# A change to a kernel

A Trainium2 kernel in raw Bass. Each change is traced through the code before it is run; then its result is given, and at the end why.

## The inputs

From the reference program:

~~~python
D_MODEL = 1024
BATCH = 1
SEQ = 256
DEPTH = 2
HEAD_DIM = 64
N_SB = 6
N_DSA = 6
N_IDX = 8
IDX_DIM = 64
TOPK_MAX = 256
N_HG = 4
HG_DK = 128
HG_DV = 64
D_FF = 4 * D_MODEL
ROPE_THETA = 500000.0
ROT_DIM = HEAD_DIM // 4
Q_BLOCK = 128
HG_CHUNK = 64
EPS = 1e-6
F_MIN = 1e-12
NEG = -1e30
W_SB = N_SB * HEAD_DIM
W_DSA = N_DSA * HEAD_DIM
W_HF = N_HG * HG_DK
W_HV = N_HG * HG_DV
IDX_SCALE = (IDX_DIM * N_IDX) ** -0.5
SPLITS = (W_SB, W_SB, W_SB,
          W_DSA, HEAD_DIM, HEAD_DIM,
          N_IDX * IDX_DIM, IDX_DIM, N_IDX,
          W_HF, W_HF, W_HV, W_HV,
          D_MODEL, D_MODEL, D_MODEL)
D_IN = sum(SPLITS)
N_MIXERS = 2
N_HY_LAYERS = (DEPTH + 1) // 2
N_AT_LAYERS = DEPTH // 2
D_MIX = D_MODEL
MEM_LEN = 256
MEM_HEADS = 4
D_MEM = MEM_HEADS * HEAD_DIM
D_MAIN = D_MIX - D_MEM
N_Q_HEADS = D_MAIN // HEAD_DIM
N_KV_HEADS = 4
GQA_GROUP = N_Q_HEADS // N_KV_HEADS
GRID_W = 64
ROPE_THETA_2 = 10000.0
ROPE_AXIS_DIM = HEAD_DIM // 2
HY_ORDER = 2
HY_SHORT = 3
def setup_inputs(seed=0):
    out = dict(first_inputs(seed))
    for name, value in second_inputs(seed + 1).items():
        if name != "x":
            out[name + "_2"] = value
    return out
def setup_inputs(seed=0):
    import zlib
    import numpy as np
    out = dict(_drawn_inputs(seed))
    spreads = {}
    factors = {'qn_dsa': 8.0,
     'kn_dsa': 8.0,
     'hgrn_lb': 3.936,
     'hgrn_onorm': 5.246,
     'ffn_norm_g_2': 3.47,
     'mem_norm_g_2': 8.0,
     'final_norm_g_2': 2.868,
     'hy_filt_b1_2': 5.543,
     'hy_filt_b2_2': 7.032,
     'hy_filt_freq_2': 8.0,
     'at_q_norm_g_2': 8.0,
     'at_k_norm_g_2': 8.0}
    for name, (base, spread) in spreads.items():
        noise = np.random.default_rng([zlib.crc32(name.encode()), seed]).standard_normal(out[name].shape)
        drawn = base * np.exp(spread * noise) if base else spread * noise
        out[name] = __import__('jax').numpy.asarray(drawn.astype(out[name].dtype))
    for name, factor in factors.items():
        out[name] = (out[name] * factor).astype(out[name].dtype)
    return out
~~~

## The kernel

This version passes the check below. Parts that the changes do not touch are left out, as marked.

~~~python
import math
from contextlib import ExitStack, contextmanager
import numpy as np
import concourse.bass as bass
from concourse import mybir
F32 = mybir.dt.float32
I32 = mybir.dt.int32
ALU = mybir.AluOpType
ACT = mybir.ActivationFunctionType
AX = mybir.AxisListType.X
P = 128
T = 256
NT = T // P
D = 1024
ND = D // P
DEPTH = 2
HD = 64
# ... lines 18 to 25 left out
ROT = HD // 4
# ... lines 27 to 38 left out
D_MAIN = 768
NM = D_MAIN // P
N_QH, N_KV, N_MEM = 12, 4, 4
N_EXP = 16
# ... lines 43 to 46 left out
ORD = 2
NC2 = ORD * D_MAIN
SLOTS = 6
MORE = 6
SLOT = 3072
TINY = -3.0e38
class Counter:
    def __init__(self, prog, name, start=0):
        self.prog, self.name, self.count = prog, name, start
        self.sem = prog.nc.alloc_semaphore(name)
        prog.counters.append(self)
    def mark(self):
        return Mark(self, self.count, self.prog.loop)
class Mark:
    def __init__(self, counter, count, loop):
        self.counter, self.count, self.loop = counter, count, loop
# ... lines 63 to 75 left out
        self.prog, self.eng, self.name = prog, eng, name
        self.sig = Counter(prog, "s_" + name)
# ... lines 78 to 91 left out
    def done(self, inst, counter=None):
        s = counter or self.sig
        inst.then_inc(s.sem, 1)
        s.count += 1
        return s.mark()
# ... lines 97 to 99 left out
class Program:
    def __init__(self, nc, per_iteration):
# ... lines 102 to 107 left out
        self.sp = Engine(self, nc.sync, "sp")
        self.engines = (self.pe, self.act, self.dve, self.pool)
        self.used = Counter(self, "used", SLOTS)
        nc.tensor.sem_inc(self.used.sem, SLOTS)
        self.landed = [Counter(self, f"landed{i}") for i in range(SLOTS + MORE)]
        self.ring = nc.alloc_sbuf_tensor("ring", [P, SLOTS, SLOT], F32)
# ... lines 114 to 118 left out
    def meet(self):
        marks = [e.sig.mark() for e in self.engines] + [self.used.mark()]
        for e in self.engines:
            e(*[m for m in marks if m.count])
        self.free_marks = [[] for _ in range(4)]
# ... lines 124 to 142 left out
    def dma(self, engine, name, pairs, *after):
        s = Counter(self, f"in_{name}")
        engine(*after)
        for to, of in pairs:
            engine.eng.dma_start(to, of).then_inc(s.sem, 16)
            s.count += 16
        return s.mark()
    def unit(self, src, rows, cols):
        slot = self.order.pop(0)
        self.order.append(slot)
        ring, at = slot
# ... lines 154 to 161 left out
    def grow(self, more):
        self.pe.eng.sem_inc(self.used.sem, MORE)
        self.used.count += MORE
        self.order += [(more, i) for i in range(MORE)]
# ... lines 166 to 168 left out
    def take(self):
        i = self.free_order.pop(0)
        self.pe(*self.free_marks[i])
        return i, self.psum[:, i, :, :]
    def give(self, i, *marks):
        self.free_marks[i] = list(marks)
        self.free_order.append(i)
class Kernel:
    def __init__(self, nc, per_iteration, ins, consts, out, probe=None):
        self.nc, self.ins, self.c, self.out = nc, ins, consts, out
        self.prog = Program(nc, per_iteration)
        p = self.prog
        self.PE, self.A, self.V, self.G = p.pe, p.act, p.dve, p.pool
        self.probes = probe
        self.room, self.names, self.fillers = ExitStack(), {}, []
    def probe(self, name, ap, *after):
        if self.probes is not None:
            o = self.nc.dram_tensor("dbg_" + name, tuple(ap.shape), F32, kind="ExternalOutput").ap()
            self.probes.append("dbg_" + name)
            m = self.prog.dma(self.G, "dbg_" + name, [(o, ap)], *after)
            self.G(m)
    def sb(self, name, shape, dt=F32):
        self.names[name] = self.names.get(name, 0) + 1
        name += f"_{self.names[name]}" if self.names[name] > 1 else ""
        return self.room.enter_context(self.nc.sbuf_tensor(name, shape, dt))
# ... lines 194 to 205 stand in the diff
        m = V.done(V.eng.tensor_scalar(out, ss, 1.0 / n, EPS, ALU.mult, ALU.add))
        A(m)
        m = A.done(A.eng.activation(out, out, ACT.Sqrt))
        V(m)
        return V.done(V.eng.reciprocal(out, out))
# ... lines 211 to 213 left out
    def normed_rows(self, x, xn, *after):
        V, A = self.V, self.A
        self.sqrt_table()
        V(*after)
        for tt in range(NT):
            A(*after[tt:tt + 1])
            m = A.done(A.eng.activation(xn[:, tt, :], x[:, tt, :], ACT.Square,
                                        accum_out=self.ss[:, tt:tt + 1]))
        m = self.rstd(self.ss[:, 0:NT], D, self.rs[:, 0:NT], m)
        A(m)
        V(m)
        for tt in range(NT):
            rs = self.rs[:, tt:tt + 1]
            mv = V.done(V.eng.tensor_scalar(xn[:, tt, 0:D // 2], x[:, tt, 0:D // 2], rs, None, ALU.mult))
            ma = A.done(A.eng.activation(xn[:, tt, D // 2:], x[:, tt, D // 2:], ACT.Copy, scale=rs))
        return mv, ma
    def turned(self, xn, xT, gain, *after):
        PE, A, V, p = self.PE, self.A, self.V, self.prog
# ... lines 232 to 255 left out
        for _ in range(n):
# ... lines 257 to 262 left out
    def project_T(self, src, xT, cols, evacuate):
        PE, p = self.PE, self.prog
        u = self.unit(src, ND, cols)
        n = cols // P
        i, ps = p.take()
        for c in range(n):
            o = ps[:, c // 2, (c % 2) * T:(c % 2) * T + T]
            for d in range(ND):
                if d == ND // 2:
                    PE(*self.xT_late)
                last = PE.eng.matmul(o, u[:, d, c * P:(c + 1) * P], xT[:, d, :],
                                     start=d == 0, stop=d == ND - 1)
        m = PE.done(last, p.used)
        flat = ps.rearrange("p a (b t) -> p (a b) t", t=T)[:, 0:n, :]
        p.give(i, *evacuate(n, flat, m))
    def project(self, src, xT, cols, evacuate):
        PE, p = self.PE, self.prog
        u = self.unit(src, ND, cols)
        i, ps = p.take()
# ... lines 282 to 289 left out
    def copy_to(self, dst, engine=None, scale=None):
        at = [0]
        def evacuate(n, ps, m):
            o = dst[:, at[0]:at[0] + n, :]
            at[0] += n
            return [self.copy(o, ps, m, engine, scale)]
        return evacuate
    def copy(self, o, i, m, engine=None, scale=None):
        engine = engine or self.A
        engine(m)
        if engine is self.A:
            r = engine.done(engine.eng.activation(o, i, ACT.Copy, scale=1.0 if scale is None else scale))
        elif scale is None:
            r = engine.done(engine.eng.tensor_copy(o, i))
        else:
            r = engine.done(engine.eng.tensor_scalar(o, i, scale, None, ALU.mult))
        self.m_copy = r
        return r
    def accumulate(self, srcs, lhsT, x, ready):
        PE, V, p = self.PE, self.V, self.prog
        PE(*ready(0))
        i, pa = p.take()
        j, pb = p.take()
        pair = (pa, pb)
        for n, (src, at, rows) in enumerate(srcs):
            PE(*(ready(n) if n else ()))
            u = self.unit(src, rows, D)
            end = n == len(srcs) - 1
            steps = [(r, tt) for r in range(rows) for tt in range(NT)]
            if end:
                steps.sort(key=lambda s: s[1])
            for r, tt in steps:
                for h in range(2):
                    last = PE.eng.matmul(pair[tt][:, h, :], lhsT[:, at + r, tt * P:(tt + 1) * P],
                                         u[:, r, h * 512:(h + 1) * 512],
                                         start=n == 0 and r == 0, stop=end and r == rows - 1)
                if end and (r, tt) == (rows - 1, 0):
                    m0 = PE.done(last)
            m1 = PE.done(last, p.used)
        marks = []
        for tt, m in ((0, m0), (1, m1)):
            V(m)
            marks.append(V.done(V.eng.tensor_tensor(x[:, tt, :], x[:, tt, :],
                                                    pair[tt].rearrange("p a b -> p (a b)"), ALU.add)))
        p.give(i, marks[0])
        p.give(j, marks[1])
        return marks
    def row_panels(self, w, n, first=0):
        out, at = [], first
        while at < n:
            r = min(3, n - at)
            out.append((w[at * P:(at + r) * P, :], at, r))
            at += r
        return out
    def setup(self):
        p, c, ins, sb = self.prog, self.c, self.ins, self.sb
        PE, A, V, G = self.PE, self.A, self.V, self.G
        self.ident = sb("ident", [P, P])
        self.x = sb("x", [P, NT, D])
        self.xT = sb("xT", [P, ND, T])
        self.xn = sb("xn", [P, NT, D])
# ... lines 351 to 354 left out
        m_x = p.dma(A, "x", [(self.x[:, :, :], ins["x"][0].rearrange("(a p) d -> p a d", p=P))])
        self.m_ident = p.dma(A, "ident", [(self.ident[:, :], c["ident"])])
        rows, at = [], 0
        self.col = {}
        for name in ("norm_mix", "norm_mlp", "hgrn_lb", "mix_norm_g_2", "ffn_norm_g_2", "mem_norm_g_2"):
            a = ins[name]
            n = math.prod(a.shape) // P
            flat = a.rearrange("a (b p) -> (a b) p", p=P) if len(a.shape) == 2 else a.rearrange("(b p) -> b p", p=P)
            rows.append((at, n, flat))
# ... lines 364 to 370 stand in the diff
        m = p.dma(p.sp, "rows", pairs)
        PE(m, self.m_ident)
        i, ps = p.take()
        PE.eng.transpose(ps[:, 0, 0:at], rowbuf[0:at, 0, :], self.ident[0:at, 0:at])
        m = PE.done(PE.eng.transpose(ps[:, 0, P:P + n_short], rowbuf[0:n_short, 1, :],
                                     self.ident[0:n_short, 0:n_short]))
        V(m)
        V.done(V.eng.tensor_copy(self.par[:, 0, 0:at], ps[:, 0, 0:at]))
        m_par = V.done(V.eng.tensor_copy(self.par[:, 1, 0:n_short], ps[:, 0, P:P + n_short]))
        p.give(i, m_par)
        self.m_par = m_par
        self.m_x = m_x
    def gains(self, name, l=0):
        at = self.col[name] + l * ND
        return self.par[:, 0, at:at + ND]
    def block1_memory(self):
        sb, p, c, A, G = self.sb, self.prog, self.c, self.A, self.G
        self.gate = sb("gate", [P, 4 * ND, T])
        self.mixT = sb("mixT", [P, ND, T])
# ... lines 390 to 397 left out
        self.work = sb("work", [P, NT, T])
        self.top8 = sb("top8", [P, NT, 8])
# ... lines 400 to 409 left out
        self.ones = sb("ones", [P, T])
# ... lines 411 to 420 left out
        V = self.V
# ... lines 422 to 432 left out
        at = self.col["hgrn_lb"]
# ... lines 434 to 454 left out
    def layer_vectors(self, l):
        p, V, G, ins = self.prog, self.V, self.G, self.ins
# ... lines 457 to 467 left out
    def held_back(self, t, *marks):
        G = self.G
# ... lines 470 to 472 left out
        PE, A, V, p = self.PE, self.A, self.V, self.prog
        PE(self.m_sqk)
        i, ps = p.take()
# ... lines 476 to 489 left out
        V.done(V.eng.scalar_tensor_tensor(out=e, in0=z, scalar=0.0, in1=e, op0=ALU.max, op1=ALU.add))
# ... lines 491 to 496 left out
    def sb_weights(self, c):
        PE, A, G = self.PE, self.A, self.G
        i, ps, e, m = self.sb_state[c]
# ... lines 500 to 516 left out
        PE, p = self.PE, self.prog
        e, m = self.sb_state[c]
        PE(m, self.m_sv)
        i, ps = p.take()
# ... lines 521 to 533 left out
    def branch(self, k, w, nrow, oT, after):
        PE, V, G, p = self.PE, self.V, self.G, self.prog
# ... lines 536 to 560 left out
    def dsa_rows(self):
        V, G = self.V, self.G
# ... lines 563 to 602 left out
    def dsa_turn(self):
        PE, p, d = self.PE, self.prog, self.dsa
# ... lines 605 to 613 left out
        for g in range(0, 9, 4):
# ... lines 615 to 621 left out
            flat = ps.rearrange("p a (b t) -> p (a b) t", t=T)
# ... lines 623 to 632 left out
    def dsa_index(self, tt):
        PE, A, V, G, p = self.PE, self.A, self.V, self.G, self.prog
# ... lines 635 to 637 left out
        hs = 4 if tt else 8
# ... lines 639 to 667 left out
    def dsa_select(self):
        V = self.V
# ... lines 670 to 674 left out
        for r in range(K_TOP // 8):
            src = self.score if r == 0 else self.work
            for tt in range(NT):
                if r:
                    V.eng.wait_ge(step, n_step - 1)
                V.eng.max(out=self.top8[:, tt, :], in_=src[:, tt, 0:(tt + 1) * P]).then_inc(step, 1)
# ... lines 681 to 697 left out
    def dsa_attend(self, tt):
        PE, A, V, p = self.PE, self.A, self.V, self.prog
# ... lines 700 to 702 left out
        slots = [0, 2, 1, 3, 4, 5] if tt else [0, 2, 4, 1, 3, 5]
# ... lines 704 to 735 left out
        for kt in range(tt + 1):
# ... lines 737 to 746 left out
        i, ps = p.take()
# ... lines 748 to 761 left out
        A, V = self.A, self.V
# ... lines 763 to 776 left out
    def hg_level(self, m_, w, free):
        A, V = self.A, self.V
        def halves(t):
# ... lines 780 to 794 left out
        PE, V, p = self.PE, self.V, self.prog
# ... lines 796 to 817 left out
    def hg_small(self):
        PE, V, p = self.PE, self.V, self.prog
        part = self.gatebuf
# ... lines 821 to 866 left out
        PE, A, V, p = self.PE, self.A, self.V, self.prog
        self.fill()
        PE(self.m_att, self.m_hvg)
        i, ps = p.take()
# ... lines 871 to 893 left out
        i, ps = p.take()
# ... lines 895 to 901 left out
    def mlp(self, l, ds):
        A, V, G, p, ins = self.A, self.V, self.G, self.prog, self.ins
        xn = self.normed_rows(self.x, self.xn, *self.m_xs)
        ready = self.turned(self.xn, self.xT, self.gcur[:, ND:], *xn)
        self.PE(*ready)
        hid, at = self.gate, [0]
        self.hid_marks = []
        def evacuate(n, ps, m):
            o = hid[:, at[0]:at[0] + n, :]
            at[0] += n
# ... lines 912 to 914 left out
            self.hid_marks.append(V.done(V.eng.tensor_tensor(o, o, o, ALU.mult)))
            return [m]
        w = ins["w_up"][ds(l, 1), :, :].rearrange("a d n -> (a d) n")
        for c in range(0, D_FF, 384):
            n = min(384, D_FF - c)
            self.project_T(w[:, c:c + n], self.xT, n, evacuate)
        w = ins["w_down"][ds(l, 1), :, :].rearrange("a d n -> (a d) n")
        self.m_xs = self.accumulate(self.row_panels(w, D_FF // P), hid, self.x,
                                    lambda n: [self.hid_marks[n]])
        self.sqrt_table()
    def block1(self):
        p, ins, A, V, PE = self.prog, self.ins, self.A, self.V, self.PE
        self.block1_memory()
# ... lines 928 to 934 stand in the diff
        self.topk_step = p.nc.alloc_semaphore("topk_step")
        with p.loop_of("layers", DEPTH) as l:
            self.sb_state, self.sb_free = {}, [None, None]
            self.hw_free = [None, None]
            self.m_sc = [None] * NT
            self.m_rel = self.m_lg = self.m_pt = None
            self.m_mix = {}
            xn = self.normed_rows(self.x, self.xn)
# ... lines 943 to 945 left out
            ready = self.turned(self.xn, self.xT, self.gcur[:, 0:ND], *xn)
            PE(*ready)
            w = ins["w_in"][ds(l, 1), :, :].rearrange("a d n -> (a d) n")
            xT = self.xT
            self.project_T(w[:, C_SQ:C_SQ + 384], xT, 384, self.copy_to(self.sqT, scale=HD ** -0.5))
            self.project_T(w[:, C_SK:C_SK + 384], xT, 384, self.copy_to(self.skT))
            self.m_sqk = self.m_copy
            def evac(dst):
                def f(ps, m):
                    self.m_ev = self.copy(dst, ps, m)
                    return [self.m_ev]
                return f
            self.project(w[:, C_SV:C_SV + 384], xT, 384, evac(self.sv[:, :, :]))
# ... lines 959 to 973 left out
            at = [0]
# ... lines 975 to 1020 left out
            self.fillers[4:4] = [
                lambda: self.project(w[:, C_HI:C_HI + 256], xT, 256, evac(self.hvg[:, :, 0:256])),
                lambda: self.project(w[:, C_HI + 256:C_HI + 512], xT, 256, silu_hg)]
# ... lines 1024 to 1034 left out
            b_hg = self.branch(2, br["w_br_hgrn"], 2, self.hg_oT, lambda: [m_hg])
            next(b_hg)
            next(b_hg)
            self.m_xs = self.accumulate(self.row_panels(br["w_out"], ND), self.mixT, self.x,
                                        lambda n: [self.m_mix[4 if n else 0]])
            self.mlp(l, ds)
# ... lines 1041 to 1052 stand in the diff
        pairs = [(self.router[:, i], ins["router_w_2"][i].rearrange("(c p) e -> p c e", p=P)) for i in range(DEPTH)]
        self.m_c2 = p.dma(G, "consts2", pairs + [(self.iota[:, :], c["iota"])])
        self.att_free = [None, None]
    def memory_units(self):
# ... lines 1057 to 1065 stand in the diff
        out, last_job = [], None
        for n, job in enumerate(jobs + [None]):
            k, was = n % 2, (n - 1) % 2
            if job:
                tt, qT, kT, v, oT = job
                i, ps = p.take()
# ... lines 1072 to 1081 left out
            if last_job:
# ... lines 1083 to 1086 left out
                for kt in range(NT):
# ... lines 1088 to 1092 left out
                mv = self.copy(pt[:, 1].rearrange("p h q -> p (h q)"), pt_ps[:, 1, :], m, V)
# ... lines 1094 to 1104 left out
            if last_job:
                PE(ma, mv)
                j, o_ps = p.take()
                for h in range(4):
                    o = slice((h % 2) * HD, (h % 2 + 1) * HD)
                    q = (h % 2) * 2 + h // 2
                    for kt in range(NT):
                        last = PE.eng.matmul(o_ps[o, h % 2, (h // 2) * P:(h // 2 + 1) * P], v1(kt, h), pt[:, kt, q, :],
                                             start=kt == 0, stop=kt == NT - 1)
                m = PE.done(last)
                out = []
                for b, e in ((0, A), (1, V)):
                    o = slice(b * HD, (b + 1) * HD)
                    out.append(self.copy(oT1[o, :, tt1 * P:(tt1 + 1) * P],
# ... lines 1119 to 1122 left out
    def attend(self, jobs):
        for out in self.attend_steps(jobs):
            pass
        return out
    def half(self, h):
# ... lines 1128 to 1135 stand in the diff
        big = 1.5 * 2.0 ** 23
        hi = 6.28125
        V(m)
        V.done(V.eng.tensor_scalar(h, ps, bias, freq, ALU.add, ALU.mult))
        V(V.last)
        V.done(V.eng.tensor_scalar(tmp, h, 1 / (2 * math.pi), big, ALU.mult, ALU.add))
        V(V.last)
        V.done(V.eng.tensor_scalar(tmp, tmp, big, None, ALU.subtract))
        for part in (hi, 2 * math.pi - hi):
            V(V.last)
            V.done(V.eng.scalar_tensor_tensor(out=h, in0=tmp, scalar=-part, in1=h, op0=ALU.mult, op1=ALU.add))
# ... lines 1147 to 1151 left out
    def hyena_filters(self):
        p, ins, c, sb = self.prog, self.ins, self.c, self.sb
        PE, A, V, G = self.PE, self.A, self.V, self.G
        with self.scope():
            featsT = sb("featsT", [N_FEAT, T])
            w1 = sb("w1", [N_FEAT, FILT])
# ... lines 1158 to 1165 stand in the diff
            ones = self.mainT[:, 7, 0:P]
            mem = sb("mem", [P, NT, D])
            n = NT * 2 * 384
# ... lines 1169 to 1178 stand in the diff
            m_ones = V.done(V.eng.memset(ones, 1.0))
            A(m_mem)
            V(m_mem)
            xn = self.normed_rows(mem, self.xn)
            A(*xn)
            PE(*self.turned(self.xn, self.xT, self.gains("mem_norm_g_2"), *xn))
# ... lines 1185 to 1193 left out
            PE(m_ones, self.m_dft)
            m_mag = m_taps = None
            m_filt = []
            for o in range(ORD):
                for q in range(2):
                    blk = slice(o * D_MAIN + q * 384, o * D_MAIN + (q + 1) * 384)
                    for tt in range(NT):
                        i, ps = p.take()
                        for d in range(2):
                            at = (2 * o + d) * D_MAIN + q * 384
# ... lines 1204 to 1263 left out
    def spectrum(self, z, zf, m):
        PE, A, V, p = self.PE, self.A, self.V, self.prog
        PE(*m)
        marks = []
        for fc in range(4):
# ... lines 1269 to 1276 left out
            marks.append(m)
        return marks
    def filtered(self, o, zf, pf, tmp, marks):
        V, G = self.V, self.G
        sp = self.spec
        V(*marks)
        G(*marks, V.last)
        for b in range(2):
            c = slice(b * 384, (b + 1) * 384)
            k = slice(o * D_MAIN + b * 384, o * D_MAIN + (b + 1) * 384)
            for f in range(2):
                mg = G.done(G.eng.tensor_tensor(tmp[:, f, c], zf[:, 2 + f, c], sp[:, 2 + f, k], ALU.mult))
            V.done(V.eng.tensor_tensor(pf[0][:, :, c], zf[:, 0:2, c], sp[:, 0:2, k], ALU.mult))
            V.done(V.eng.tensor_tensor(pf[1][:, :, c], zf[:, 0:2, c], sp[:, 2:4, k], ALU.mult))
            V(V.last, mg)
            V.done(V.eng.tensor_tensor(pf[0][:, :, c], pf[0][:, :, c], tmp[:, :, c], ALU.subtract))
            V(V.last)
            V.done(V.eng.tensor_tensor(tmp[:, 0, c], zf[:, 2, c], self.spec_i0[:, k], ALU.mult))
            V.done(V.eng.tensor_tensor(tmp[:, 1, c], zf[:, 3, c], sp[:, 1, k], ALU.mult))
            V(V.last)
            yield V.done(V.eng.tensor_tensor(pf[1][:, :, c], pf[1][:, :, c], tmp[:, :, c], ALU.add))
    def hyena(self):
# ... lines 1299 to 1313 stand in the diff
            PE(*self.turned(self.xn, self.xT, self.gains("mix_norm_g_2", 0), *self.m_xn))
            w = ins["hy_w_in_2"][0]
            sw = self.par[:, 1, :]
            uc_marks = {}
            def streams(c0):
                def f(n, ps, m):
                    m = self.copy(uT[:, c0:c0 + n, 1:T + 1], ps, m, A)
                    V(m)
                    for k in range(c0, c0 + n):
                        o = ucT[:, k, :]
                        V.done(V.eng.tensor_scalar(o, uT[:, k, 0:T], sw[:, k:k + 1], None, ALU.mult))
                    for j in (1, 2):
                        for k in range(c0, c0 + n):
                            V(V.last)
                            uc_marks[k] = V.done(V.eng.scalar_tensor_tensor(
                                out=ucT[:, k, :], in0=uT[:, k, j:j + T], scalar=sw[:, j * NU + k:j * NU + k + 1],
                                in1=ucT[:, k, :], op0=ALU.mult, op1=ALU.add))
# ... lines 1331 to 1333 left out
            for c0 in order:
                self.project_T(w[:, c0 * P:(c0 + 3) * P], self.xT, 384, streams(c0))
            chunks = list(range(NM)) + list(range(2 * NM, 3 * NM))
# ... lines 1337 to 1351 left out
            pf = [ucT[:, k:k + NM, :].rearrange("p a b -> p (a b)").rearrange("p (a b) -> p a b", a=2) for k in (0, 2 * NM)]
            z = xv[:, :, D_MAIN:]
            A(*uc_marks.values())
            halves = list(self.filtered(0, zf, pf, tmp, self.spectrum(z, zf, xv_marks)))
            self.project_T(w[:, NU * P:NU * P + 256], self.xT, 256, self.copy_to(self.cqT))
            PE(self.m_copy)
            xz = []
            for b in range(2):
                PE(halves[b])
                i, ps = p.take()
                for tt in range(NT):
                    for fc in range(4):
                        last = PE.eng.matmul(ps[:, tt, 0:384], self.idft[:, fc, tt * P:(tt + 1) * P],
                                             pf[fc // 2][:, fc % 2, b * 384:(b + 1) * 384], start=fc == 0, stop=fc == 3)
# ... lines 1366 to 1369 left out
                p.give(i, m)
                xz.append(m)
            cross = self.attend_steps(self.cross_jobs(0))
            next(cross)
            marks = self.spectrum(z, zf, xz)
# ... lines 1375 to 1408 stand in the diff
            tmp = sb("tmp3", [P, 4, 512])
            dup = sb("dup", [P, NT, N_KV, 2, HD])
            qT = sb("qT", [P, NM, T])
            kT = sb("kT", [P, N_KV, T])
            m_in = p.dma(G, "gqa", [
                (gain[:, 0, :], ins["at_q_norm_g_2"].broadcast_to((P, HD))),
                (gain[:, 1, :], ins["at_k_norm_g_2"].broadcast_to((P, HD))),
                (cs[:, :, :, :, :], self.c["axial"])])
            PE(*self.turned(self.xn, self.xT, self.gains("mix_norm_g_2", 1), *self.m_xn))
            w = ins["at_w_in_2"][0]
            V(m_in)
            def rows(c0, heads, k):
# ... lines 1421 to 1428 left out
                m = V.done(V.eng.tensor_reduce(ss.rearrange("p (t h) -> p t h", t=NT),
                                               sq.rearrange("p t (h e) -> p t h e", e=HD), AX, ALU.add))
# ... lines 1431 to 1439 left out
                half = heads * HD // 2
# ... lines 1441 to 1462 left out
            self.project_T(w[:, W:W + 256], self.xT, 256, self.copy_to(self.cqT))
            PE(self.m_copy)
            m_cross = self.attend(self.cross_jobs(1))
            PE(*marks)
            srcs = [lambda tt, c=c: qkv[:, tt, c * P:(c + 1) * P] for c in range(NM)]
            srcs += [lambda tt, c=c: dup[:, tt, c].rearrange("p a b -> p (a b)") for c in range(N_KV)]
            dst = [qT[:, c, :] for c in range(NM)] + [kT[:, c, :] for c in range(N_KV)]
            for g, n in ((0, 4), (4, 2), (6, 4)):
# ... lines 1471 to 1475 left out
                o = qT[:, g:g + n, :] if g < NM else kT[:, g - NM:g - NM + n, :]
                m = self.copy(o, ps.rearrange("p a (b t) -> p (a b) t", t=T)[:, 0:n, :], m)
                p.give(i, m)
            PE(m)
            per = N_QH // N_KV
            jobs = [(tt, lambda h, g=g: qT[self.half(h), 2 * g + h // 2, :],
                     lambda h, g=g: kT[self.half(h), (4 * g + h) // per, :],
# ... lines 1483 to 1515 stand in the diff
            for tt in range(NT):
                for d in range(ND):
                    if d == ND // 2:
                        PE(*self.xT_late)
                    last = PE.eng.matmul(ps[:, 0, tt * N_EXP:(tt + 1) * N_EXP], self.xT[:, d, tt * P:(tt + 1) * P],
                                         self.router[:, i, d, :], start=d == 0, stop=d == ND - 1)
# ... lines 1522 to 1525 left out
            lg = ps[:, 0, 0:NT * N_EXP].rearrange("p (a e) -> p a e", a=NT)
            V.done(V.eng.tensor_reduce(s[:, 0:NT], lg, AX, ALU.max))
            V(V.last)
            m = V.done(V.eng.tensor_tensor(af, lg, s[:, 0:NT].unsqueeze(2).broadcast_to((P, NT, N_EXP)), ALU.subtract))
# ... lines 1530 to 1533 left out
            V.done(V.eng.tensor_reduce(s[:, 4:4 + NT], af, AX, ALU.add))
# ... lines 1535 to 1537 left out
            m = V.done(V.eng.tensor_tensor(af, af, s[:, 4:4 + NT].unsqueeze(2).broadcast_to((P, NT, N_EXP)), ALU.mult))
            PE(m)
            k, ps = p.take()
            for tt in range(NT):
                last = PE.eng.transpose(ps[0:N_EXP, 0, tt * P:(tt + 1) * P], aff[:, tt, :], self.ident[:, :])
            m = PE.done(last)
            V(m)
            m = V.done(V.eng.tensor_copy(affT, ps[0:N_EXP, 0, 0:T]))
            p.give(k, m)
            for r in range(CAP // 8):
                src = affT if r == 0 else work
                V(V.last)
                V.done(V.eng.max(out=top8[:, :], in_=src))
                V(V.last)
                V.done(V.eng.match_replace(out=work, in_to_replace=top8[:, :], in_values=src, imm_value=TINY))
# ... lines 1553 to 1561 stand in the diff
                last = PE.eng.transpose(ps[:, 0, tt * N_EXP:(tt + 1) * N_EXP], slot[:, tt * P:(tt + 1) * P], self.ident[0:N_EXP, 0:N_EXP])
            m = PE.done(last)
            V(m)
            m = V.done(V.eng.tensor_copy(slots[:, :, :], ps[:, 0, 0:NT * N_EXP].rearrange("p (a e) -> p a e", a=NT)))
            p.give(k, m)
            V(m, self.m_c2)
            for tt in range(NT):
                pk = pick[:, tt].rearrange("p (e r) -> p e r", r=CAP)
                V.done(V.eng.tensor_tensor(pk, slots[:, tt, :].unsqueeze(2).broadcast_to((P, N_EXP, CAP)),
                                           self.iota[:, :].unsqueeze(1).broadcast_to((P, N_EXP, CAP)), ALU.is_equal))
            V(V.last)
            for tt in range(NT):
                pk, sh = (t[:, tt].rearrange("p (e r) -> p e r", r=CAP) for t in (pick, share))
                m = V.done(V.eng.tensor_tensor(sh, pk, aff[:, tt, :].unsqueeze(2).broadcast_to((P, N_EXP, CAP)), ALU.mult))
# ... lines 1576 to 1582 left out
            m = self.copy(shareT[:, :, :], ps.rearrange("p a (b t) -> p (a b) t", t=T), m)
# ... lines 1584 to 1589 left out
    def expert_group(self, i, g, ds, pick, pick_g, shareT, share_g, xgT, sig, hid, hidT, y, gain):
        p, ins = self.prog, self.ins
        PE, A, V = self.PE, self.A, self.V
# ... lines 1593 to 1595 left out
        k, ps = p.take()
# ... lines 1597 to 1611 left out
        ky, py = p.take()
# ... lines 1613 to 1634 left out
        def down(e):
# ... lines 1636 to 1646 left out
            for r0 in range(0, NM, 3):
                u = self.unit(w[r0 * P:(r0 + 3) * P, :], 3, D)
                for r in range(3):
                    j, c = (r0 + r) // 2, (r0 + r) % 2
                    for b in range(2):
                        last = PE.eng.matmul(py[32 * e:32 * e + 32, b, :], hidT[:, e % 2, c, 32 * j:32 * j + 32],
                                             u[:, r, b * 512:(b + 1) * 512], start=r0 + r == 0, stop=r0 + r == NM - 1)
                m = PE.done(last, p.used)
# ... lines 1655 to 1661 left out
        ma = self.copy(y[:, 0, :], py[:, 0, :], m, A)
        mv = self.copy(y[:, 1, :], py[:, 1, :], m, V)
        p.give(ky, ma, mv)
        PE(ma, mv)
        self.m_xs = []
        for tt in range(NT):
            k, ps = p.take()
            for b in range(2):
                last = PE.eng.matmul(ps[:, b, :], share_g[:, tt * P:(tt + 1) * P], y[:, b, :], start=True, stop=True)
            m = PE.done(last)
            V(m)
            m = V.done(V.eng.tensor_tensor(self.x[:, tt, :], self.x[:, tt, :], ps.rearrange("p a b -> p (a b)"), ALU.add))
            p.give(k, m)
# ... lines 1675 to 1684 stand in the diff
            g = self.sb("final_gain", [P, D])
            m = p.dma(self.G, "final", [(g[:, :], self.ins["final_norm_g_2"].unsqueeze(0).broadcast_to((P, D)))])
            V(m, *self.m_xn)
            stored = Counter(p, "stored")
            out = self.out[0].rearrange("(a p) d -> p a d", p=P)
            for tt in range(NT):
                m = V.done(V.eng.tensor_tensor(self.xn[:, tt, :], self.xn[:, tt, :], g[:, :], ALU.mult))
                self.prog.sp(m)
                self.nc.sync.dma_start(out[:, tt, :], self.xn[:, tt, :]).then_inc(stored.sem, 16)
                stored.count += 16
            self.prog.sp(stored.mark())
    def run(self):
        self.setup()
        with self.scope():
# ... lines 1699 to 1703 left out
def constants():
# ... lines 1705 to 1719 left out
    half = ROT // 2
# ... lines 1721 to 1751 left out
def build(new_bass, arrays):
    per_iteration = {}
    for _ in range(2):
        nc = new_bass()
        aps = {n: nc.dram_tensor(n, a.shape, F32, kind="ExternalInput").ap() for n, a in arrays.items()}
        ins = {n[3:]: a for n, a in aps.items() if n.startswith("in_")}
# ... lines 1758 to 1769 left out
~~~

## The check

Each version is built for the chip and then run in the instruction-level simulator with its race detector on. The run must end, and the outputs must be finite and agree with the reference within bounds. A version can fail by a data race, a semaphore race, a deadlock, NaN or inf, wrong values, a read of memory that it has not written, or a refusal by the build. The simulator fills memory that was never written with NaN and refuses most reads of bytes that still belong to an earlier tile. The race detector takes semaphore waits and drains, with what follows from them, as order. Queue order serves between TensorE's matmuls and transposes, except in the row-tile case below; on another engine it does not order a compute instruction's write after an earlier compute instruction's read, whatever the distance. It also counts as data races, when nothing orders them, two engines on one PSUM bank and 32-partition quadrant, reads included; two matmuls from different row tiles of one tiling mode into one bank and quadrant; and two Pool instructions in which different Q7 cores both read or both write the same 16 partitions, the cores being counted from each operand's start partition. A wait on an engine's compute instruction covers its earlier compute instructions. Most reads of SBUF or PSUM bytes last written under another tensor's name are refused, padding included.

## Change 1, to the kernel above

~~~diff
--- before.py
+++ after.py
@@ -194,12 +194,17 @@
     def flat(self, t):
         return t[:, :, :].rearrange("p a b -> p (a b)")
     @contextmanager
-    def scope(self):
+    def scope(self, meet=True):
         outer = self.room
         with ExitStack() as self.room:
             yield
-            self.prog.meet()
+            if meet:
+                self.prog.meet()
         self.room = outer
+    def grow_ring(self):
+        p = self.prog
+        p.pe(*[e.last for e in p.engines if e.sig.count])
+        p.grow(self.sb("more_ring", [P, MORE, SLOT]))
     def rstd(self, ss, n, out, after):
         V, A = self.V, self.A
         V(after)
@@ -364,7 +369,7 @@
             self.col[name] = at
             at += n
         n_short = 3 * 3 * NM
-        rowbuf = sb("rowbuf", [P, 2, P])
+        rowbuf = self.xn[:, 0, 0:2 * P].rearrange("p (a b) -> p a b", a=2)
         self.par = sb("par", [P, 2, P])
         pairs = [(rowbuf[a:a + n, 0, :], f) for a, n, f in rows]
         pairs.append((rowbuf[0:n_short, 1, :], ins["hy_short_w_2"][0].rearrange("a (b p) -> (a b) p", p=P)))
@@ -928,7 +933,7 @@
         self.gatebuf = self.big2[:, :, :]
         self.hg_oT = self.skT[:, 0:2, :]
         self.dsa_oT = self.sqT[:, :, :]
-        A(self.m_x)
+        A(self.m_x, self.m_par)
         V(self.m_x)
         p.sp(self.m_x)
         ds = bass.ds
@@ -1041,12 +1046,11 @@
     def block2_memory(self):
         sb, p, ins, c = self.sb, self.prog, self.ins, self.c
         G, V, PE = self.G, self.V, self.PE
-        self.mkT = sb("mkT", [P, DEPTH, 2, T])
-        self.mv = sb("mv", [P, DEPTH, NT, N_MEM * HD])
+        self.mkT, self.mv = [None, sb("mkT1", [P, 2, T])], [None, sb("mv1", [P, NT, N_MEM * HD])]
         self.router = sb("router", [P, DEPTH, ND, N_EXP])
         self.iota = sb("iota", [P, CAP])
         self.mainT = sb("mainT", [P, ND, T])
-        self.cqT = sb("cqT", [P, 2, T])
+        self.low = sb("low", [P, 3 * NM + 4, T])
         self.prob = self.flat(self.xn).rearrange("p (k h t) -> p k h t", k=2, h=4)
         self.probT = self.flat(self.xT).rearrange("p (k a h q) -> p k a h q", k=2, a=NT, h=4)
         self.st = sb("st", [P, 64])
@@ -1057,9 +1061,9 @@
         units = []
         for i in range(DEPTH):
             w = self.ins["w_mem_kv_2"][i]
-            units.append(lambda w=w, i=i: self.project_T(w[:, 0:256], self.xT, 256, self.copy_to(self.mkT[:, i])))
+            units.append(lambda w=w, i=i: self.project_T(w[:, 0:256], self.xT, 256, self.copy_to(self.mkT[i])))
             units.append(lambda w=w, i=i: self.project(w[:, 256:512], self.xT, 256,
-                                                       lambda ps, m: [self.copy(self.mv[:, i], ps, m)]))
+                                                       lambda ps, m: [self.copy(self.mv[i][:, :, :], ps, m)]))
         return units
     def attend_steps(self, jobs):
         PE, A, V, p, scale = self.PE, self.A, self.V, self.prog, HD ** -0.5
@@ -1128,8 +1132,8 @@
         return slice((h % 2) * HD, (h % 2 + 1) * HD)
     def cross_jobs(self, i):
         return [(tt, lambda h: self.cqT[self.half(h), h // 2, :],
-                 lambda h: self.mkT[self.half(h), i, h // 2, :],
-                 lambda kt, h: self.mv[:, i, kt, h * HD:(h + 1) * HD], self.mainT[:, NM:NM + 2, :])
+                 lambda h: self.mkT[i][self.half(h), h // 2, :],
+                 lambda kt, h: self.mv[i][:, kt, h * HD:(h + 1) * HD], self.mainT[:, NM:NM + 2, :])
                 for tt in range(NT)]
     def sine(self, ps, bias, freq, h, tmp, m):
         A, V = self.A, self.V
@@ -1158,8 +1162,9 @@
             w2 = sb("w2", [FILT, FILT])
             w3 = sb("w3", [FILT, 4 * D_MAIN])
             vec = sb("vec", [FILT, 3])
-            decay = sb("decay", [P, NT, D_MAIN])
-            hs = sb("hs", [P, NT, NC2])
+            streams = self.low[:, 0:3 * NM, :].rearrange("p a b -> p (a b)")
+            hs = streams[:, 0:NT * NC2].rearrange("p (a n) -> p a n", a=NT)
+            decay = streams[:, NT * NC2:].rearrange("p (a n) -> p a n", a=NT)
             hd = sb("hd", [P, NT, NC2])
             h1, h2 = self.cqT[0:FILT, 0, :], self.cqT[0:FILT, 1, :]
             tmp = self.mainT[0:FILT, 6, :]
@@ -1169,10 +1174,11 @@
             taps, mag = (self.flat(t)[:, 0:n].rearrange("p (a d n) -> p a d n", a=NT, d=2) for t in (self.xn, mem))
             rn = self.flat(self.mainT)[:, 0:384]
             skip = self.spec_i0[0:1, :]
-            m_mem = p.dma(p.sp, "mem", [(mem[:, :, :], ins["mem_2"][0].rearrange("(a p) d -> p a d", p=P))], G.last)
+            p.sp(*[e.last for e in p.engines])
+            m_mem = p.dma(p.sp, "mem", [(mem[:, :, :], ins["mem_2"][0].rearrange("(a p) d -> p a d", p=P))])
             m = p.dma(p.sp, "filt", [
                 (featsT[:, :], c["featsT"]), (w1[:, :], ins["hy_filt_w1_2"][0]), (w2[:, :], ins["hy_filt_w2_2"][0]),
-                (w3[:, :], ins["hy_filt_w3_2"][0]), (decay[:, :, :], c["decay"]),
+                (w3[:, :], ins["hy_filt_w3_2"][0]), (decay, c["decay"]),
                 (skip, ins["hy_skip_2"].rearrange("a o c -> a (o c)"))]
                 + [(vec[:, k:k + 1], ins[n].rearrange("a f -> f a")) for k, n in
                    enumerate(("hy_filt_b1_2", "hy_filt_b2_2", "hy_filt_freq_2"))])
@@ -1299,15 +1305,16 @@
         p, ins, sb = self.prog, self.ins, self.sb
         PE, A, V, G = self.PE, self.A, self.V, self.G
         NU = 3 * NM
-        with self.scope():
+        ucT, self.idft = self.low[:, 0:NU, :], self.low[:, NU:NU + 4, :]
+        with self.scope(meet=False):
+            self.cqT = sb("cqT", [P, 2, T])
+            self.mkT[0], self.mv[0] = sb("mkT0", [P, 2, T]), sb("mv0", [P, NT, N_MEM * HD])
             self.dft = sb("dft", [P, NT, 2 * T])
-            self.idft = sb("idft", [P, 4, T])
             self.spec = sb("spec", [P, 4, NC2])
             self.spec_i0 = sb("spec_i0", [P, NC2])
             self.m_dft = p.dma(G, "dft", [(self.dft[:, :, :], self.c["dft"]), (self.idft[:, :, :], self.c["idft"])])
             self.hyena_filters()
             uT = sb("uT", [P, NU, T + 2])
-            ucT = sb("ucT", [P, NU, T])
             xv = sb("xv", [P, NT, 2 * D_MAIN])
             V.done(V.eng.memset(uT[:, :, 0:1], 0.0))
             V.done(V.eng.memset(uT[:, :, T + 1:T + 2], 0.0))
@@ -1375,34 +1382,37 @@
             next(cross)
             m_cross = next(cross)
             halves = list(self.filtered(1, zf, pf, tmp, marks))
-            def ready(n):
-                if n == 0:
-                    return m_cross
-                b = n - 1
-                PE(halves[b])
-                i, ps = p.take()
-                for q in range(3):
-                    for fc in range(4):
-                        last = PE.eng.matmul(ps[:, q // 2, (q % 2) * T:(q % 2) * T + T],
-                                             pf[fc // 2][:, fc % 2, (3 * b + q) * P:(3 * b + q + 1) * P],
-                                             self.idft[:, fc, :], start=fc == 0, stop=fc == 3)
-                m = PE.done(last)
-                V(m)
-                m = V.done(V.eng.tensor_tensor(self.mainT[:, 3 * b:3 * b + 3, :],
-                                               ps.rearrange("p a (b t) -> p (a b) t", t=T)[:, 0:3, :],
-                                               ucT[:, NM + 3 * b:NM + 3 * b + 3, :], ALU.mult))
-                p.give(i, m)
-                return [m]
-            w = ins["w_out_2"][0]
-            panels = self.row_panels(w, ND, NM) + self.row_panels(w, NM)
-            self.m_xs = self.accumulate(panels, self.mainT, self.x, ready)
-            self.m_xn = self.normed_rows(self.x, self.xn, *self.m_xs)
+        def ready(n):
+            if n == 0:
+                return m_cross
+            b = n - 1
+            PE(halves[b])
+            if b == 1:
+                self.grow_ring()
+            i, ps = p.take()
+            for q in range(3):
+                for fc in range(4):
+                    last = PE.eng.matmul(ps[:, q // 2, (q % 2) * T:(q % 2) * T + T],
+                                         pf[fc // 2][:, fc % 2, (3 * b + q) * P:(3 * b + q + 1) * P],
+                                         self.idft[:, fc, :], start=fc == 0, stop=fc == 3)
+            m = PE.done(last)
+            V(m)
+            m = V.done(V.eng.tensor_tensor(self.mainT[:, 3 * b:3 * b + 3, :],
+                                           ps.rearrange("p a (b t) -> p (a b) t", t=T)[:, 0:3, :],
+                                           ucT[:, NM + 3 * b:NM + 3 * b + 3, :], ALU.mult))
+            p.give(i, m)
+            return [m]
+        w = ins["w_out_2"][0]
+        panels = self.row_panels(w, ND, NM) + self.row_panels(w, NM)
+        self.m_xs = self.accumulate(panels, self.mainT, self.x, ready)
+        self.m_xn = self.normed_rows(self.x, self.xn, *self.m_xs)
     def gqa(self):
         p, ins, sb = self.prog, self.ins, self.sb
         PE, A, V, G = self.PE, self.A, self.V, self.G
         NH = N_QH + N_KV
         W = (NH + N_KV) * HD
-        with self.scope():
+        with self.scope(meet=False):
+            self.cqT = sb("cqT", [P, 2, T])
             qkv = sb("qkv", [P, NT, W])
             gain = sb("gain", [P, 2, HD])
             cs = sb("cs", [P, NT, 2, 2, 16])
@@ -1483,33 +1493,38 @@
                      lambda kt, h, g=g: qkv[:, kt, (NH + (4 * g + h) // per) * HD:(NH + (4 * g + h) // per + 1) * HD],
                      self.mainT[:, 2 * g:2 * g + 2, :]) for g in range(3) for tt in range(NT)]
             m = self.attend(jobs)
-            self.m_xs = self.accumulate(self.row_panels(ins["w_out_2"][1], ND), self.mainT, self.x, lambda n: m + m_cross)
-            self.m_xn = self.normed_rows(self.x, self.xn, *self.m_xs)
+        PE(*m, *m_cross)
+        self.grow_ring()
+        self.m_xs = self.accumulate(self.row_panels(ins["w_out_2"][1], ND), self.mainT, self.x, lambda n: [])
+        self.m_xn = self.normed_rows(self.x, self.xn, *self.m_xs)
     def experts(self, i):
         p, ins, sb = self.prog, self.ins, self.sb
         PE, A, V, G = self.PE, self.A, self.V, self.G
         NG = N_EXP // 4
+        self.prog.meet()
         with self.scope():
             aff = sb("aff", [P, NT, N_EXP])
-            affT, work = (self.cqT[0:N_EXP, k, :] for k in range(2))
-            main, xT = self.flat(self.mainT), self.flat(self.xT)
+            top8 = sb("top8b", [N_EXP, 8])
+            slots = sb("slots", [P, NT, N_EXP])
+            low, main, xT = (self.flat(t) for t in (self.low, self.mainT, self.xT))
+            at = [0]
+            def part(*shape):
+                n = math.prod(shape)
+                at[0] += n
+                v = low[:, at[0] - n:at[0]]
+                if len(shape) == 1:
+                    return v
+                names = "abc"[:len(shape)]
+                return v.rearrange(f"p ({' '.join(names)}) -> p {' '.join(names)}", **dict(zip(names[:-1], shape)))
+            affT, work, slot, ones = (part(T)[0:N_EXP, :] for _ in range(4))
+            pick_g, share_g = part(NT, P), part(T)
+            sig, hid, y, hidT = part(2, 256), part(2, 256), part(2, 512), part(2, 2, 96)
             W = N_EXP * CAP
             pick = main[:, 0:NT * W].rearrange("p (a w) -> p a w", a=NT)
             share = main[:, NT * W:2 * NT * W].rearrange("p (a w) -> p a w", a=NT)
             shareT = xT[:, 0:NG * T].rearrange("p (a t) -> p a t", a=NG)
             xgT = xT[:, NG * T:NG * T + ND * P].rearrange("p (a t) -> p a t", a=ND)
-            slot = sb("slot", [N_EXP, T])
-            ones = sb("ones3", [N_EXP, T])
-            top8 = sb("top8b", [N_EXP, 8])
-            slots = sb("slots", [P, NT, N_EXP])
-            pick_g = sb("pick_g", [P, NT, P])
-            share_g = sb("share_g", [P, T])
-            sig = sb("sig", [P, 2, 256])
-            hid = sb("hid", [P, 2, 256])
-            hidT = sb("hidT", [P, 2, 2, 96])
-            y = sb("y", [P, 2, 512])
-            p.grow(sb("more_ring", [P, MORE, SLOT]))
-            m_ones = V.done(V.eng.memset(ones[:, :], 1.0))
+            m_ones = V.done(V.eng.memset(ones, 1.0))
             gain = self.gains("ffn_norm_g_2", i)
             PE(*self.turned(self.xn, self.xT, gain, *self.m_xn), self.m_c2)
             k, ps = p.take()
@@ -1553,9 +1568,9 @@
             V(V.last)
             V.done(V.eng.tensor_scalar(work, work, 2 * NEG, None, ALU.is_lt))
             V(V.last, m_ones)
-            V.done(V.eng.tensor_tensor_scan(slot[:, :], ones[:, :], work, 0.0, ALU.mult, ALU.add))
+            V.done(V.eng.tensor_tensor_scan(slot, ones, work, 0.0, ALU.mult, ALU.add))
             V(V.last)
-            m = V.done(V.eng.tensor_tensor(slot[:, :], slot[:, :], work, ALU.mult))
+            m = V.done(V.eng.tensor_tensor(slot, slot, work, ALU.mult))
             PE(m)
             k, ps = p.take()
             for tt in range(NT):
@@ -1675,10 +1690,10 @@
             self.m_xs.append(m)
     def block2(self):
         self.block2_memory()
-        self.hyena()
-        self.experts(0)
-        self.gqa()
-        self.experts(1)
+        for i, mixer in enumerate((self.hyena, self.gqa)):
+            with self.scope():
+                mixer()
+                self.experts(i)
     def finish(self):
         p, V, A = self.prog, self.V, self.A
         with self.scope():
~~~

### Trace

1. The diff, hunk by hunk.
 - `scope(meet=True)` gets an option. `grow_ring` makes PE wait on every `e.last`, then calls `grow` on a new `more_ring` (6 x 3072 x 4 = 73728 bytes a partition, `used` +6).
 - `rowbuf` becomes a view of `xn`, and A waits on `m_par` before block 1.
 - `mkT`/`mv` are split by layer. `low` [P, 22, 256] is new, and `cqT` moves into the mixers.
 - `hs`/`decay` become views of `low[:, 0:18]`, and SP waits on all engines before the memory DMA.
 - `ucT`/`idft` become views of `low`. `ready` and the out-projection leave the hyena scope, which no longer meets. The ring grows at `b == 1`.
 - `gqa` gets the same treatment. `experts` meets first and carves its small buffers from `low`.
 - `block2` wraps each mixer and its experts in a scope.

2. `rowbuf`. SP's DMAs write `xn[:, 0, 0:256]` and PE transposes it. Could block 1 overwrite it early? The first writer of `xn` is A's Square in `normed_rows`. `A(self.m_x, self.m_par)` waits for V's copy, which itself waited for the transposes. V's write to `xn[:, tt, 0:512]` follows `V(m)` on A's result. The view is 2 x 128 per partition, written and read under one name. Ordered.

3. `low`, first tenant. 18 x 256 = 4608 elements; `hs` takes 2 x 1536 = 3072 and `decay` 2 x 768 = 1536, an exact fit. `idft` sits in rows 18 to 21, disjoint from both. The `decay` DMA on SP may land on block-1 bytes, and SP is not in `meet`; `p.sp(*[e.last for e in p.engines])` holds it until all four engines have passed their latest signalled instruction.

4. `h1, h2 = self.cqT[0:FILT, ...]` are read in `hyena_filters`. The new `self.cqT = sb(...)` runs before that call. `mkT[0]`, `mv[0]` are also assigned first, and the lambdas of `memory_units` index the list when called, so `None` is never used. `mkT[1]`/`mv[1]` are allocated in `block2_memory` and outlive hyena, as gqa needs.

5. `ucT` replaces `hs`/`decay`. The filters' inner `with self.scope():` keeps the default meet, so their readers are finished before V writes `ucT`. `pf` flattens six contiguous rows of 256 into 2 x 768; the row stride in `low` is the same 256. The slices remain legal.

6. Leaving the hyena scope without a meet frees `dft`, `spec`, `xv`, `cqT`, `mkT0`. Who writes those bytes next? Only `more_ring`. `ready` after the scope reads `pf`, `idft` and `ucT`, all held in `low`, and writes `mainT`, so nothing freed is read. Before growth PE waits on the last marks of PE, A, V and G; V's covers `filtered` and G's the `mg` products. The cross attention's PE reads of `mkT0` precede PE's last mark, made in `ready(1)`. `experts` meets before `aff` is written.

7. The growth count. `used` starts at 6. With one increment per unit, unit k (from zero) needs used >= k+1 to reuse the slot of k-6. The wait inside `unit` is left out; this is the value that six slots require. Panels are n=0 (rows 6 to 7), n=1 (rows 0 to 2), n=2 (rows 3 to 5). Call the n=2 unit k. `grow_ring` runs in `ready(2)`, after the matmuls of unit k-1 are issued. The order is then six ring slots followed by six new ones.

8. Units k to k+5 take ring slots and need k+1 to k+6; with k units done, used is 6+k without the growth. So those values are reached by the old increments, and units k+6 to k+11 need the +6, after which used is 12+k. The sum is right if increments come in queue order.

9. Is unit k-1 surely done at the `sem_inc`? Its signal is `PE.done(last, p.used)`, on `used` and not on `sig`; the latest PE `sig` mark is `ready(1)`'s, before those matmuls. So the printed waits do not cover unit k-1. If the increment fires early, used reads 11+k with unit k-1 still running, and unit k+5 (waiting for k+6) could overwrite its slot. The Trainium skill (PSUM page) warns that an increment on a sequencer-only instruction may fire before earlier matmuls complete. Against that, this increment sits on the TensorE queue, where the check accepts queue order between TensorE instructions. Whether `sem_inc` counts as one, and whether the left-out `last` or engine call covers more, is not printed. This stays open as a C or B risk.

10. In timing, unit k+5 falls in `experts`. SP prefetches and does not meet, but five transfers come first. PE also waits for `halves[1]` and the other `e.last` marks before the increment, though these do not depend on unit k-1.

11. gqa: `PE(*m, *m_cross)` then `grow_ring`. The last `PE.done` of `attend` comes after every earlier unit's matmuls, so PE's own mark covers all of them here; the second growth has no such gap. The lambda returning `[]` loses nothing, because PE has already waited on `m` and `m_cross`. After experts(0) the outer `scope()` meets before the next mixer allocates. Restoring the ring is in left-out lines.

12. `experts` views in `low`: 4 x 256 + 256 + 256 = 1536, plus 512 + 512 + 1024 + 384 = 3968, below 5632. `part(2, 2, 96)` names a, b, c and yields [P, 2, 2, 96]. `self.prog.meet()` precedes the memset of `ones`, so late reads of `ucT`/`idft` are finished. `affT`, `work` and `slot` begin at partition 0 as before, keeping DVE operands in one quadrant. `finish` needs only `xn`, and nothing there changed.

13. Space in experts. Rings 147456; `ident` 512; `x`, `xT`, `xn` 24576; `par` 1024; `mkT1`, `mv1` 4096; `router` 1024; `iota` 128 (CAP 32, from the 32-column slices); `mainT` 8192; `low` 22528; `st` 256; `aff`, `top8`, `slots` 288. Total 210080 of about 212992, plus unseen small tensors. During the filters the new printed sum is roughly 211.3 thousand bytes, against 212.4 thousand in the passing kernel (`rowbuf`, `hs`, `decay`, `idft` out, `low` in; FILT taken as 64). The unseen residue that fitted there fits here too. In the rest of hyena the new sum is about 1 KiB below the old. The build should place it.

14. Deadlock. Every mark in `grow_ring` and the new SP wait was traced earlier and depends on no later unit. PSUM use in `accumulate` remains three of four pairs. No cycle.

15. Weighing: values, shapes, first writes and lifetimes close. The riskiest new access is the reuse of freed hyena bytes by `more_ring`, closed by `p.pe(*[e.last ...])` before `p.grow`. The remaining doubt is the mid-accumulate `sem_inc` against unit k-1. The counts of step 8 agree with queue order, so the forecast is a pass, with a semaphore race as the leading alternative.

Verdict before the run: it passes the check (chance of passing: 66 in 100).

### Result

The version failed with a semaphore race.

~~~text
SemaphoreRace: SP (I-6997) waits for semaphore $105 used >= 115, which can be met by PE (I-4382) (incremented it to 115) and also by PE (I-4385) (incremented it to 121): on hardware the wait may pass after either.
~~~

## Trying a fix

Step 9 found it. Its unit k-1, with k = 109, is `PE (I-4382)`, raising `used` to 115; the growth `sem_inc` is `PE (I-4385)`, raising it to 121. Unit k+5 owns SP's wait for 115. `meet` formerly supplied the missing wait on `used`.

~~~diff
--- before.py
+++ after.py
@@ -204,5 +204,5 @@
     def grow_ring(self):
         p = self.prog
-        p.pe(*[e.last for e in p.engines if e.sig.count])
+        p.pe(*[e.last for e in p.engines if e.sig.count], p.used.mark())
         p.grow(self.sb("more_ring", [P, MORE, SLOT]))
     def rstd(self, ss, n, out, after):
~~~

PE now waits for 115 before adding six, so the increment to 121 follows every increment that SP's wait counts. Both growths get this order. Unit k-1 needs only earlier increments, so no cycle arises; counts and space are unchanged. `meet` already gives PE such a mark. What remains is a fault that the race hid, perhaps in the freed hyena bytes or in the left-out restoring of the ring. Chance of passing: 84 in 100.

The patched version passed the check.

The pass confirms that the wait on `used` closes the reported race and that no further fault stops the run; it was not run on a chip. It cures the fault. PE now issues neither the growth nor the `ready(2)` matmuls before unit k-1 has completed. The wait inside `unit` and the definition of `last` are left out, so that unit k+5 owns SP's wait and that `e.last` does not cover unit k-1 are inferred; the message and the pass agree with both. At the second growth, by step 11, PE's own mark already covers the matmuls, so the extra mark there is not needed for this order. No other printed growth needs mending.

## Why change 1 failed

For a wait for at least a count, an increment that it did not count but that can meet it in place of one counted is safe only when ordered after the wait or after the increments counted. Queue order gave neither: by the Trainium skill's PSUM page, semaphore operations run on the sequencer, which waits only for dispatch. On a chip too, by that page, the slot's weights could be overwritten early.

The trace in hindsight. Step 9 reached the cause: "So the printed waits do not cover unit k-1." It then set against this that "this increment sits on the TensorE queue, where the check accepts queue order between TensorE instructions". The step itself left open whether `sem_inc` counts as such an instruction, and it cites the page's warning about sequencer increments; the run shows that the check's grant of queue order did not extend to this semaphore operation. Step 15 then rested its forecast of a pass on that queue order. Its claim that "lifetimes close" is false for unit k-1's ring slot, which SP could refill while that unit still ran.

The printed `meet` would have shown it: it lists every `e.sig.mark()` and adds `self.used.mark()` separately. Step 6 weighed the removed meet for the freed buffers only, and missed that it also waited on `used` before the growth. Step 11 holds.

To carry over. When a direct `sem_inc` is moved past a removed barrier, check, for each wait on that counter that does not count it, that it is ordered after the wait or after the increments that the wait counts, because completion increments of matmuls still running may land after it. A wait on that counter's latest mark gives the second order; a wait on the engine's other counter gives it only if its mark comes after those matmuls, since it covers only work up to that mark.
